# A change to a kernel

A Trainium2 kernel in Tile. Each change is traced through the code before it is run; then its result is given, and at the end why.

## The inputs

From the reference program:

~~~python
D_MODEL = 1024
BATCH = 1
SEQ = 128
DEPTH = 2
DEC_BATCH = 1
DEC_SEQ = 512
PAST_LEN = 128
GRID_W = 64
EPS = 1e-6
MLA_HEADS = 8
MLA_NOPE = 64
MLA_ROPE = 32
MLA_QK = MLA_NOPE + MLA_ROPE
MLA_V = 64
MLA_Q_RANK = 384
MLA_KV_RANK = 256
MLA_WIDTH = MLA_HEADS * MLA_V
ROPE_THETA = 10000.0
ATTN_BLOCK = 128
GDN_HEADS = 4
GDN_DK = 128
GDN_DV = 128
GDN_KW = GDN_HEADS * GDN_DK
GDN_VW = GDN_HEADS * GDN_DV
GDN_CHUNK = 64
CONV_W = 5
CM_GROUPS = 4
CM_CHUNK = 128
CM_WIDTH = 512
CM_GW = CM_WIDTH // CM_GROUPS
N_BRANCH = 3
BRANCH_W = 512
SPLIT_SIZES = (MLA_Q_RANK, MLA_KV_RANK, MLA_ROPE, MLA_WIDTH,
               2 * GDN_KW + GDN_VW, 2 * GDN_HEADS, 2 * GDN_HEADS, GDN_VW,
               CM_WIDTH, CM_WIDTH, CM_WIDTH, N_BRANCH * D_MODEL)
D_IN = sum(SPLIT_SIZES)
kernel_name = "hybrid_mla_gdn_chunkmlp_prefix_diffusion_step"
~~~

The reference program's inputs, by name, type and shape:

~~~text
x_prompt: float32 [1, 128, 1024]
x_sample: float32 [1, 512, 1024]
cache_ckv: float32 [1, 2, 128, 256]
cache_krope: float32 [1, 2, 128, 32]
state_gdn: float32 [1, 2, 2, 4, 128, 128]
c: float32 [1, 1024]
c_ctx: float32 [1024]
norm_g: float32 [2, 1024]
w_mod: float32 [2, 1024, 3072]
b_mod: float32 [2, 3072]
w_in: float32 [2, 1024, 7856]
q_a_norm: float32 [2, 384]
w_uq: float32 [2, 384, 768]
kv_a_norm: float32 [2, 256]
w_ukv: float32 [2, 256, 1024]
q_norm: float32 [2, 96]
k_norm: float32 [2, 96]
conv_w: float32 [2, 5, 1536]
a_log: float32 [2, 2, 4]
dt_bias: float32 [2, 2, 4]
gdn_onorm: float32 [2, 128]
cm_ln_g: float32 [2, 512]
cm_ln_b: float32 [2, 512]
w_s: float32 [2, 4, 128, 128]
b_s: float32 [2, 4, 128]
w_branch: float32 [2, 3, 512, 1024]
w_o: float32 [2, 1024, 1024]
~~~

## The kernel

This version passes the check below. Parts that the changes do not touch are left out, as marked.

~~~python
from contextlib import ExitStack
import concourse.bass as bass
import concourse.tile as tile
from concourse import mybir
from concourse._compat import with_exitstack
F32 = mybir.dt.float32
F32R = mybir.dt.float32r
I32 = mybir.dt.int32
AF = mybir.ActivationFunctionType
ALU = mybir.AluOpType
AX = mybir.AxisListType
PSUM = bass.MemoryType.PSUM
P = 128
NT = 640
NL = 512
HF = 320
KM = 8
DEPTH = 2
NB = {"G": 13, "V": 3, "qkv": 8, "C": 5, "D": 6, "ld": 1, "th": 4, "iv": 7, "Q": 8, "R": 12, "raw": 3, "hi": 3, "lo": 3}
EPS = 1e-6
HP = 100000
QK_SCALE = 96.0 ** -0.5
GELU_C = 0.7978845608028654
GELU_A = 0.044715
B_CQ, B_CKV, B_ZA, B_QKV, B_ZB, B_CU, B_CV, B_ZC, B_GL = 0, 3, 5, 9, 21, 25, 29, 33, 37
BLOCK_COLS = (
    [128 * j for j in range(3)]
    + [384 + 128 * j for j in range(2)]
    + [672 + 128 * j for j in range(4)]
    + [1184 + 128 * j for j in range(12)]
    + [2736 + 128 * j for j in range(4)]
    + [3248 + 128 * j for j in range(4)]
    + [3760 + 128 * j for j in range(4)]
    + [4272 + 128 * j for j in range(4)]
    + [4784 + 128 * j for j in range(24)]
)
class Kern:
    pass
@with_exitstack
def trunk_kernel(ctx: ExitStack, tc: tile.TileContext, a, o, depth=DEPTH, dump=None):
    nc = tc.nc
    V, S, G, PE = nc.vector, nc.scalar, nc.gpsimd, nc.tensor
    const = ctx.enter_context(tc.tile_pool(name="const", bufs=1))
    lay = ctx.enter_context(tc.tile_pool(name="lay", bufs=2))
    sb = ctx.enter_context(tc.tile_pool(name="sb", bufs=2))
    ps = ctx.enter_context(tc.tile_pool(name="ps", bufs=2, space=PSUM))
    uid = [0]
    def T(shape, tag, dt=F32, bufs=None, pool=None):
        uid[0] += 1
        kw = {} if bufs is None else {"bufs": bufs}
        return (pool or sb).tile(shape, dt, tag=tag, name=f"{tag}_{uid[0]}", **kw)
    def pdense():
        return T([P, 512], "dn", pool=ps, bufs=2)
    def pnorm():
        return T([P, 512], "p2", pool=ps, bufs=2)
    def p1():
        return T([P, 512], "mm", pool=ps, bufs=2)
    def p2():
        return T([P, 1024], "p2", pool=ps, bufs=2)
    def X(tag, shape, dt=F32):
        return T(shape, tag, dt, bufs=NB[tag])
    def rsqrt(v, y, w):
        V.tensor_scalar(w.bitcast(I32), v.bitcast(I32), 1, None, ALU.logical_shift_right)
        V.tensor_scalar(y.bitcast(I32), w.bitcast(I32), -1.0, float(0x5F3759DF), ALU.mult, ALU.add)
        for _ in range(3):
            V.tensor_tensor(w, v, y, ALU.mult)
            V.scalar_tensor_tensor(w, w, -0.5, y, ALU.mult, ALU.mult)
            V.scalar_tensor_tensor(y, w, 1.5, y, ALU.add, ALU.mult)
        return y
    def R(shape):
        return X("R", shape)
    def dbg(name, t):
        if dump and name in dump:
            nc.sync.dma_start(dump[name], t)
    def cload(name, shape):
        t = T(shape, "c_" + name, pool=const)
        nc.sync.dma_start(t, a[name])
        return t
    cc = cload("cc", [P, KM, 2])
    ident = cload("ident", [P, P])
    dram = ctx.enter_context(tc.tile_pool(name="dram", bufs=1, space=bass.MemoryType.DRAM))
    xt = [None] * KM
    xsrc = [a["xT"][:, k, :] for k in range(KM)]
    masks = T([P, 2, P], "c_masks", pool=const)
    LE, GE = range(2)
    ones = T([P, P], "c_ones", pool=const)
    V.memset(ones, 1.0)
    strict = T([P, 2, P], "c_strict", F32R, pool=const)
    m01 = T([P, 2], "c_m01", pool=const)
    halves = T([P, 2], "c_halves", pool=const)
    i16 = T([P, 16], "c_i16", pool=const)
    msk16 = T([P, 32], "c_msk16", pool=const)
    cos = T([P, 6, 32], "c_cos", pool=const)
    sin = T([P, 6, 32], "c_sin", pool=const)
    ropeT = T([P, NT], "c_ropeT", pool=const)
    s32 = T([P, KM, 32], "c_s32", pool=const)
    V.memset(s32, 0.0)
    cth = T([P, KM, 2], "c_cth", pool=const)
    S.activation(cth, cc, AF.Tanh, scale=0.5)
    V.scalar_tensor_tensor(cth, cth, 1.0, cc, ALU.add, ALU.mult)
    V.tensor_scalar(s32[:, :, 0:2], cth, 0.5, None, ALU.mult)
    def wload(src):
        w = X("raw", [P, 512])
        nc.sync.dma_start(w[:, 0 : src.shape[1]], src)
        return w
    def split_w(w, hi, lo):
        S.copy(hi, w)
        V.tensor_tensor(lo, w, hi, ALU.subtract)
    def wsplit(src, m=P):
        n = src.shape[1]
        w, hi, lo = wload(src), X("hi", [P, 512], F32R), X("lo", [P, 512], F32R)
        with tc.high_priority(HP):
            split_w(w[:, 0:n], hi[:, 0:n], lo[:, 0:n])
        return [(hi[:, c : c + m], lo[:, c : c + m]) for c in range(0, n, m)]
    def mm3(out, ah, al, bh, bl, start, stop):
        PE.matmul(out, ah, bh, start=start, stop=False)
        PE.matmul(out, ah, bl, start=False, stop=False)
        PE.matmul(out, al, bh, start=False, stop=stop)
    def dense(wk, xh, xl, evac, m=P):
        for hf in range(2):
            acc = pdense()
            cs = slice(hf * HF, hf * HF + HF)
            for k, (wh, wl) in enumerate(wk):
                mm3(acc[0:m, 0:HF], wh, wl, xh[k][:, cs], xl[k][:, cs], k == 0, k == len(wk) - 1)
            with tc.high_priority(HP):
                evac(acc[0:m, 0:HF], hf * HF, hf * HF + HF)
    class Mod:
        def __init__(self, l):
            self.l = l
            self.bm = T([P, 24], "bmod", pool=lay)
            nc.sync.dma_start(self.bm, a["b_mod"][l])
            self.ng = T([P, KM], "normg", pool=lay)
            nc.sync.dma_start(self.ng, a["norm_g"][l])
            self.raw = T([P, 24, 2], "mod", pool=lay)
            self.sc = T([P, KM, 2], "scale", pool=lay)
            self.gate = T([P, KM, 2], "gate", pool=lay)
        def group(self, g, psum=p2):
# ... lines 138 to 149 left out
            gs = slice(4 * g, 4 * g + 4)
            m = self.raw[:, gs, :]
            bc = lambda v: v.unsqueeze(2).broadcast_to([P, 4, 2])
            V.tensor_tensor(m, pm[:, 0:P].rearrange("p (q c) -> p q c", c=32)[:, :, 0:2], bc(self.bm[:, gs]), ALU.add)
# ... lines 154 to 159 left out
    STREAMS = ((0, NL, 0), (NL, NT, 1))
    def norm_add(k):
        if k == 0:
            nsum[0] = X("C", [P, NT])
        sq = nsum[0] if k == 0 else X("C", [P, NT])
        S.activation(sq, xt[k], AF.Square)
        if 0 < k < KM - 1:
            V.tensor_tensor(nsum[0], nsum[0], sq, ALU.add)
        return sq
# ... lines 169 to 182 left out
    def make_h(rs, md, k):
        n = X("qkv", [P, NT])
        hi = T([P, NT], f"hh{k}", F32R, bufs=1)
        lo = T([P, NT], f"hl{k}", F32R, bufs=1)
        for c0, c1, s in STREAMS:
            cs, shift = slice(c0, c1), md.raw[:, k, s : s + 1]
            V.scalar_tensor_tensor(n[:, cs], xt[k][:, cs], md.sc[:, k, s : s + 1], rs[:, cs], ALU.mult, ALU.mult)
            S.activation(hi[:, cs], n[:, cs], AF.Identity, bias=shift)
            V.scalar_tensor_tensor(lo[:, cs], n[:, cs], shift, hi[:, cs], ALU.add, ALU.subtract)
        return hi, lo
    def tanh2(psrc, tag="th"):
        t = X("th", [P, HF])
        S.activation(t, psrc, AF.Tanh, scale=0.5)
        return t
    def split2(f):
        hi = X("qkv", [P, NT], F32R)
        S.copy(hi, f)
        lo = X("qkv", [P, NT], F32R)
        V.tensor_tensor(lo, f, hi, ALU.subtract)
        return hi, lo
    def spill(t):
        uid[0] += 1
        d_ = dram.tile([P, NT], F32, tag=f"sp{uid[0]}", name=f"sp{uid[0]}")
        nc.sync.dma_start(d_, t)
        return d_
    mods = []
    nsum = [None]
    def layer(l, md, hh, hl, fill, early):
        K = Kern()
        def lvec(name, shape, src=None):
            t = T(shape, "l_" + name, pool=lay)
            nc.sync.dma_start(t, a[name][l] if src is None else src)
            return t
        def win(b, evac):
            wk = early.pop(b, None) or wsplit(a["w_in"][l, b, 0]) + wsplit(a["w_in"][l, b, 1])
            dense(wk, hh, hl, evac)
# ... lines 219 to 235 left out
        V.tensor_tensor(xa, tok[:, :, 32:40], bc58(dtb), ALU.add)
        ya = T([P, 5, 8], "g_ya", bufs=1)
        S.activation(ya, xa, AF.Abs)
        S.activation(ya, ya, AF.Exp, scale=-1.0)
        za = T([P, 5, 8], "g_za", bufs=1)
        V.tensor_scalar(za, ya, 2.0, None, ALU.add)
        V.reciprocal(za, za)
        V.tensor_tensor(za, za, ya, ALU.mult)
        z2 = T([P, 5, 8], "g_z2", bufs=1)
        V.tensor_tensor(z2, za, za, ALU.mult)
# ... lines 246 to 264 left out
        for j, m in enumerate((masks[:, LE, :], masks[:, GE, :], None, None, ones)):
            if m is not None:
                PE.matmul(pg[:, 40 * j : 40 * j + 40], m, gflat, start=True, stop=True)
            else:
                for n, part in enumerate((gh, gl)):
                    PE.matmul(pg[:, 40 * j : 40 * j + 40], strict[:, j - 2, :], part.rearrange("p a b -> p (a b)"), start=(n == 0), stop=(n == 1))
        E = T([P, 5, 5, 8], "g_E", bufs=1)
# ... lines 272 to 278 left out
        def conv_block(j, outs):
# ... lines 280 to 283 left out
            def evac(acc, c0, c1):
                if c0 == 0:
                    S.copy(buf[:, 2:322], acc)
                else:
                    S.copy(buf[:, 322:514], acc[:, 0:192])
                    S.copy(buf[:, 518:646], acc[:, 192:320])
# ... lines 290 to 292 left out
            for w in range(1, 5):
                V.scalar_tensor_tensor(cv, buf[:, w : w + 644], convw[:, j, w : w + 1], cv, ALU.mult, ALU.add)
            th = X("C", [P, 644])
            S.activation(th, cv, AF.Tanh, scale=0.5)
            V.scalar_tensor_tensor(outs[0], th[:, 0:512], 1.0, cv[:, 0:512], ALU.add, ALU.mult)
            V.scalar_tensor_tensor(outs[1], th[:, 516:644], 1.0, cv[:, 516:644], ALU.add, ALU.mult)
        brB = []
        def qkv_head(h):
            out = []
            for j in (h, 4 + h, 8 + h):
                t = X("qkv", [P, 5, P])
                conv_block(j, (t[:, 0:4, :], t[:, 4, :]))
                out.append(t)
            return out
        def gdn_head(h, qT, kT, vT):
# ... lines 308 to 360 left out
            Y = inverse(Bc, br2)
# ... lines 362 to 369 left out
            for d in range(2):
                s0 = T([P, P], "Q", bufs=NB["Q"])
                nc.sync.dma_start(s0, a["state"][l, d, h])
                st.append(s0)
            zdone = [0] * 5
            def vnew(d, t, rp):
                pvn = p1()
                PE.matmul(pvn[:, 0:P], Y[d][:, t, :], rp, start=True, stop=True)
                vs = None
                if t != (3, 0)[d]:
                    vs = X("Q", [P, P])
                    S.activation(vs, pvn[:, 0:P], AF.Copy, scale=res[:, d, t : t + 1])
                S.activation(vn[d][:, t, :], pvn[:, 0:P], AF.Copy, scale=br2[:, d, t : t + 1])
                return vs
            def att_out(t, acc_z):
                po = p1()
                PE.matmul(po[:, 0:P], at[0][:, t, :], vn[0][:, t, :], start=True, stop=False)
                PE.matmul(po[:, 0:P], at[1][:, t, :], vn[1][:, t, :], start=False, stop=True)
                if acc_z:
                    V.tensor_tensor(z[:, t, :], po[:, 0:P], z[:, t, :], ALU.add)
                else:
                    V.tensor_copy(z[:, t, :], po[:, 0:P])
            for d in range(2):
                vs = vnew(d, 4, vt[:, 4, :])
                pc = p1()
                PE.matmul(pc[:, 0:P], kt_[:, 4, :], vs, start=True, stop=True)
                sc_ = T([P, P], "Q", bufs=NB["Q"])
                S.copy(sc_, pc[:, 0:P])
                nc.sync.dma_start(o["new_state"][l, d, h], sc_)
            att_out(4, False)
            for step in range(4):
                for d in range(2):
                    t = step if d == 0 else 3 - step
                    col = 4 * d + h
                    pks = p1()
                    PE.matmul(pks[:, 0:P], kT[:, t, :], st[d], start=True, stop=True)
                    PE.matmul(pks[:, P : 2 * P], qT[:, t, :], st[d], start=True, stop=True)
                    rp = T([P, P], "Q", bufs=NB["Q"])
                    V.scalar_tensor_tensor(rp, pks[:, 0:P], nE[:, d, t, col : col + 1], vt[:, t, :], ALU.mult, ALU.add)
                    if zdone[t] == 0:
                        S.activation(z[:, t, :], pks[:, P : 2 * P], AF.Copy, scale=E[:, d, t, col : col + 1])
                    else:
                        V.scalar_tensor_tensor(z[:, t, :], pks[:, P : 2 * P], E[:, d, t, col : col + 1], z[:, t, :], ALU.mult, ALU.add)
                    vs = vnew(d, t, rp)
                    if step < 3:
                        pkv = p1()
                        PE.matmul(pkv[:, 0:P], kt_[:, t, :], vs, start=True, stop=True)
                        sn = T([P, P], "Q", bufs=NB["Q"])
                        V.scalar_tensor_tensor(sn, st[d], E[:, 4, t, col : col + 1], pkv[:, 0:P], ALU.mult, ALU.add)
                        st[d] = sn
# ... lines 420 to 422 left out
            ssz = T([P, 5], "ssz", bufs=2)
            junk = T([P, P], "Q", bufs=NB["Q"])
            for t in range(5):
                S.activation(junk, z[:, t, :], AF.Square, accum_out=ssz[:, t : t + 1])
# ... lines 427 to 445 left out
        def inverse(B, br2):
            u4 = lambda t_: t_.rearrange("p (d a) b -> p d a b", d=2)
            Br = X("iv", [P, 5, 32])
            for q in range(4):
                qs = slice(32 * q, 32 * q + 32)
                S.copy(Br[qs], B[qs, :, qs])
            D16 = X("iv", [P, 5, 16])
            V.tensor_scalar(D16, Br[:, :, 0:16], m01[:, 0:1], None, ALU.mult)
            V.scalar_tensor_tensor(D16, Br[:, :, 16:32], m01[:, 1:2], D16, ALU.mult, ALU.add)
            Bd, Bb = X("iv", [P, 10, 16]), X("iv", [P, 5, 16])
            V.tensor_tensor(Bb, D16, br2[:, 1, :].unsqueeze(2).broadcast_to([P, 5, 16]), ALU.mult)
            V.tensor_tensor(Bd[:, 0:5], D16, br2[:, 0, :].unsqueeze(2).broadcast_to([P, 5, 16]), ALU.mult)
            MIR = [16 * (j // 16) + 15 - j % 16 for j in range(32)]
            V.stream_shuffle(Bd[:, 5:10], Bb[:, :, 15::-1], MIR)
            Y16 = X("iv", [P, 10, 16])
            S.copy(Y16, i16.unsqueeze(1).broadcast_to([P, 10, 16]))
            for s in range(15):
                n = 15 - s
                sh = X("iv", [P, 10, 16])
                V.stream_shuffle(sh[:, :, 0:n], Bd[:, :, s + 1 : 16], [16 * (j // 16) + s for j in range(32)])
                V.tensor_tensor(sh[:, :, 0:n], sh[:, :, 0:n], Y16[:, :, s : s + 1].broadcast_to([P, 10, n]), ALU.mult)
                V.tensor_tensor(Y16[:, :, s + 1 : 16], Y16[:, :, s + 1 : 16], sh[:, :, 0:n], ALU.subtract)
            Ym = X("iv", [P, 5, 16])
            V.stream_shuffle(Ym, Y16[:, 5:10, 15::-1], MIR)
            L_, R_, Y2 = X("iv", [P, 5, 32]), X("iv", [P, 5, 32]), X("iv", [P, 10, 32])
            lo16, up16 = slice(0, 16), slice(16, 32)
            for dst, src, c in ((L_[:, :, lo16], Y16[:, 0:5], 0), (L_[:, :, up16], Ym, 1), (R_[:, :, lo16], Ym, 0), (R_[:, :, up16], Y16[:, 0:5], 1),
                                (Y2[:, 0:5, lo16], Y16[:, 0:5], 0), (Y2[:, 5:10, up16], Ym, 1)):
                S.activation(dst, src, AF.Copy, scale=m01[:, c : c + 1])
            LT = X("iv", [P, 5, 32])
# ... lines 476 to 478 left out
            V.scalar_tensor_tensor(brs, br2[:, 1, :], m01[:, 1:2], brs, ALU.mult, ALU.add)
            Bm = X("iv", [P, 5, 32])
            V.tensor_tensor(Bm, Br, msk16.unsqueeze(1).broadcast_to([P, 5, 32]), ALU.mult)
            V.tensor_tensor(Bm, Bm, brs.unsqueeze(2).broadcast_to([P, 5, 32]), ALU.mult)
            v32 = lambda p_: p_[:, 0:160].rearrange("p (a b) -> p a b", b=32)
            pa = p2()
            for t in range(5):
                for q in range(4):
                    qs = slice(32 * q, 32 * q + 32)
                    PE.matmul(pa[qs, 32 * t : 32 * t + 32], Bm[qs, t, :], LT[qs, t, :], start=True, stop=True, tile_position=(32 * q, 32 * q))
            t1 = X("iv", [P, 5, 32])
            S.copy(t1, v32(pa))
            pb = p2()
# ... lines 492 to 496 left out
            V.tensor_tensor(Y2[:, 5:10, lo16], R_[:, :, lo16], v32(pb)[:, :, lo16], ALU.subtract)
            Y2T = X("iv", [P, 10, 32])
            V.transpose(Y2T, Y2)
            V.tensor_tensor(u4(Y2T), u4(Y2T), br2.unsqueeze(3).broadcast_to([P, 2, 5, 32]), ALU.mult)
            Y = [X("G", [P, 5, P]), X("G", [P, 5, P])]
            for d in range(2):
                G.memset(Y[d], 0.0)
            YT = X("iv", [P, 5, 64])
            G.memset(YT, 0.0)
            for q in range(4):
                qs = slice(32 * q, 32 * q + 32)
                S.copy(Y[0][qs, :, qs], Y2[qs, 0:5])
                S.copy(Y[1][qs, :, qs], Y2[qs, 5:10])
                d = 0 if q < 2 else 1
                c = 32 * (q % 2)
                S.copy(YT[qs, :, c : c + 32], Y2T[qs, 5 * d : 5 * d + 5, :])
            pc = p2()
            for t in range(5):
                for b in range(2):
# ... lines 516 to 519 left out
                    PE.matmul(pc[s0, cs], B[s1, t, s0], Y2T[s1, 5 + t, :], start=True, stop=True, tile_position=(a1, a0))
            t2 = X("iv", [P, 5, 32])
            S.copy(t2, pc[:, 0:160].rearrange("p (a b) -> p a b", b=32))
            pd = p2()
# ... lines 524 to 544 left out
            for t in range(5):
                cs = slice(64 * t, 64 * t + 64)
                PE.matmul(pf[up_, cs], B[lo_, t, up_], YT[lo_, t, :], start=True, stop=True, tile_position=(0, 64))
                PE.matmul(pf[lo_, cs], B[up_, t, lo_], YT[up_, t, :], start=True, stop=True, tile_position=(64, 0))
            t3 = X("iv", [P, 5, 64])
            S.copy(t3, pf[:, 0:320].rearrange("p (a b) -> p a b", b=64))
            pg_ = p2()
# ... lines 552 to 558 left out
        def silu_block(b, tag):
            zt = X(tag, [P, NT])
            def evac(acc, c0, c1):
                th = tanh2(acc)
                V.scalar_tensor_tensor(zt[:, c0:c1], th, 1.0, acc, ALU.add, ALU.mult)
            win(b, evac)
            return zt
        def gelu_block(b, tag):
            gt_ = T([P, NT], tag, bufs=1)
            def evac(acc, c0, c1):
                q_ = X("th", [P, HF])
                S.activation(q_, acc, AF.Square)
                V.scalar_tensor_tensor(q_, q_, 1.0 / GELU_A, acc, ALU.add, ALU.mult)
                S.activation(q_, q_, AF.Tanh, scale=GELU_C * GELU_A)
                V.scalar_tensor_tensor(gt_[:, c0:c1], q_, 1.0, acc, ALU.add, ALU.mult)
            win(b, evac)
            return gt_
        heads = [qkv_head(0), qkv_head(1)]
        gd = [gdn_head(0, *heads[0])]
        next(gd[0])
        gd.append(gdn_head(1, *heads[1]))
        next(gd[1])
        next(gd[0])
        next(gd[0], None)
        gv = [gelu_block(B_CV + q, f"ya{q}") for q in range(4)]
        heads.append(qkv_head(2))
        gd.append(gdn_head(2, *heads[2]))
        next(gd[2])
        next(gd[1])
        next(gd[1], None)
        with tc.high_priority(HP):
            vnt = []
# ... lines 591 to 604 left out
            for t in range(5):
                V.tensor_scalar(vnt[t], vnt[t], mv[:, t, 0:1], lrs[:, t : t + 1], ALU.subtract, ALU.mult)
        cu = [gelu_block(B_CU + q, f"ya{4 + q}") for q in range(4)]
        heads.append(qkv_head(3))
        gd.append(gdn_head(3, *heads[3]))
        next(gd[3])
        next(gd[2])
        next(gd[2], None)
        brC = []
        wsT = X("C", [P, 4, P])
# ... lines 615 to 624 left out
        lngh = T([P, 4], "lngh", bufs=1)
        V.tensor_scalar(b2, b2, 0.5, None, ALU.mult)
        V.tensor_scalar(lngh, lng, 0.5, None, ALU.mult)
        for q in range(4):
            zc = silu_block(B_ZC + q, "D")
            V.tensor_tensor(cu[q], cu[q], zc, ALU.mult)
            for t0, t1 in ((0, 4), (4, 5)):
                n, cs = t1 - t0, slice(t0 * P, t1 * P)
                psv = pdense()
                for t in range(t0, t1):
                    PE.matmul(psv[:, (t - t0) * P : (t - t0 + 1) * P], vnt[t][:, q * P : (q + 1) * P], wsT[:, q, :], start=True, stop=True)
                sv = X("ld", [P, 4, P])
                V.scalar_tensor_tensor(sv[:, 0:n, :], psv[:, 0 : n * P].rearrange("p (a b) -> p a b", b=P), lngh[:, q : q + 1],
                                       b2[:, q, :].unsqueeze(1).broadcast_to([P, n, P]), ALU.mult, ALU.add)
                V.tensor_tensor(cu[q][:, cs], cu[q][:, cs], sv[:, 0:n, :].rearrange("p a b -> p (a b)"), ALU.mult)
            brC.append(cu[q])
        next(gd[3])
        next(gd[3], None)
        yacc = []
        left = [0]
        def mod_fill():
            if fill:
                next(fill[0])
                left[0] = 1 - left[0]
                if left[0] == 0:
                    fill.pop(0)
        def branch(n, brs):
            bh, bl = [], []
            for q, f in enumerate(brs):
                if n == 0:
                    mod_fill()
                if n < 2:
                    u = X("ld", [P, NT])
                    nc.sync.dma_start(u, f)
                    f = silu_block((B_ZA, B_ZB)[n] + q, "C")
                    V.tensor_tensor(f, f, u, ALU.mult)
                hi, lo = split2(f)
                bh.append(hi)
                bl.append(lo)
            for m in range(KM):
                if n == 0:
                    mod_fill()
                ga = {}
                def ev1(acc, c0, c1):
                    ga[c0] = X("th", [P, HF])
                    S.activation(ga[c0], acc, AF.Tanh, scale=0.5)
                win(B_GL + 8 * n + m, ev1)
                first = len(yacc) <= m
                if first:
                    yacc.append(T([P, NT], f"ya{m}", bufs=1))
                y = yacc[m]
                def ev2(acc, c0, c1):
                    if first:
                        V.scalar_tensor_tensor(y[:, c0:c1], ga[c0], 1.0, acc, ALU.add, ALU.mult)
                    else:
                        V.scalar_tensor_tensor(ga[c0], ga[c0], 1.0, acc, ALU.add, ALU.mult)
                        V.tensor_tensor(y[:, c0:c1], y[:, c0:c1], ga[c0], ALU.add)
                dense(wsplit(a["w_branch"][l, n, m]), bh, bl, ev2)
# ... lines 683 to 697 left out
        def lowrank(b0, n, norm, tag):
            his, los, sqs = [], [], []
            for j in range(n):
                hi = X("D" if n == 3 else "C", [P, NT], F32R)
                lo = X("D" if n == 3 else "C", [P, NT], F32R)
                sq = X("qkv", [P, NT])
                his.append(hi)
                los.append(lo)
                sqs.append(sq)
                def evac(acc, c0, c1):
                    S.activation(hi[:, c0:c1], acc, AF.Copy, scale=norm[:, j : j + 1])
                    V.scalar_tensor_tensor(lo[:, c0:c1], acc, norm[:, j : j + 1], hi[:, c0:c1], ALU.mult, ALU.subtract)
                    S.activation(sq[:, c0:c1], acc, AF.Square)
                    if tag == "ckv" and c0:
                        S.copy(ckvc[:, j, :], acc[:, 192:320])
# ... lines 713 to 718 left out
            return his, los, pss
        ckvc = T([P, 2, P], "iv", bufs=NB["iv"])
        cqh, cql, pss = lowrank(B_CQ, 3, qa, "cq")
        rqv = R([P, 5])
# ... lines 723 to 728 left out
        rkv = T([P, 6], "rkv", bufs=1)
# ... lines 730 to 736 left out
        pt = p1()
        cks = T([P, 2, P], "iv", bufs=NB["iv"])
        for j in range(2):
            V.tensor_scalar(cks[:, j, :], ckvc[:, j, :], kva[:, j : j + 1], None, ALU.mult)
            PE.transpose(pt[:, j * P : (j + 1) * P], cks[:, j, :], ident)
        nck = T([P, 256], "iv", bufs=NB["iv"])
        V.tensor_scalar(nck, pt[:, 0:256], rkv[:, 4:5], None, ALU.mult)
        nc.sync.dma_start(o["new_ckv"][l], nck)
        cch = T([P, 2, P], "iv", bufs=NB["iv"])
        nc.sync.dma_start(cch, a["cache_ckvT"][l])
        cchh = T([P, 2, P], "iv", F32R, bufs=NB["iv"])
        cchl = T([P, 2, P], "iv", F32R, bufs=NB["iv"])
        for j in range(2):
            S.copy(cchh[:, j, :], cch[:, j, :])
            V.tensor_tensor(cchl[:, j, :], cch[:, j, :], cchh[:, j, :], ALU.subtract)
        krt = T([P, 6, 32], "krt", bufs=1)
        V.tensor_copy(krt[:, 0:5, :], tok[:, :, 0:32])
        nc.sync.dma_start(krt[:, 5, :], a["cache_krope"][l])
        ksq = T([P, 6, 32], "ksq", bufs=1)
        V.tensor_tensor(ksq, krt, krt, ALU.mult)
        ssr = T([P, 6], "ssr", bufs=1)
        V.tensor_reduce(ssr, ksq, AX.X, ALU.add)
        V.tensor_scalar(ssr, ssr, 1.0 / 96, EPS, ALU.mult, ALU.add)
        krot = T([P, 6, 32], "krot", bufs=1)
        kv4 = krt.rearrange("p t (a b c) -> p (t a) b c", a=2, b=2)
        ko4 = ksq.rearrange("p t (a b c) -> p (t a) b c", a=2, b=2)
        V.tensor_tensor(krot, krt, kcos, ALU.mult)
        s4 = ksin.rearrange("p t (a b c) -> p (t a) b c", a=2, b=2)
        V.tensor_tensor(ko4[:, :, 0, :], kv4[:, :, 1, :], s4[:, :, 0, :], ALU.mult)
        V.tensor_tensor(ko4[:, :, 1, :], kv4[:, :, 0, :], s4[:, :, 1, :], ALU.mult)
        V.tensor_tensor(krot, krot, ksq, ALU.add)
        brA = []
        def awsplit(src, n):
            w, hi, lo = X("G", [P, 576]), X("G", [P, 576], F32R), X("G", [P, 576], F32R)
            nc.sync.dma_start(w[:, 0:n], src)
            split_w(w[:, 0:n], hi[:, 0:n], lo[:, 0:n])
            return hi, lo
        class Pair:
            pass
        h2 = lambda p_: p_.rearrange("p (a b) -> p a b", b=512)[:, :, 0:HF]
        n2 = lambda t_: t_.rearrange("p (a b) -> p a b", b=HF)
        def prep(hp, pr):
            pr.qT = []
            ss = R([P, 2, 5])
            sq = [X("G", [P, NT]), X("G", [P, NT])]
            for j in range(2):
                wuh, wul = awsplit(a["w_uq"][l, 2 * hp + j], 384)
                pq = p2()
                for hf in range(2):
                    cs = slice(hf * HF, hf * HF + HF)
                    for k in range(3):
                        ks = slice(k * P, (k + 1) * P)
                        mm3(pq[:, 512 * hf : 512 * hf + HF], wuh[:, ks], wul[:, ks], cqh[k][:, cs], cql[k][:, cs], k == 0, k == 2)
                qf, qh, ql = X("G", [P, NT]), X("G", [P, NT], F32R), X("G", [P, NT], F32R)
                V.scalar_tensor_tensor(n2(qf), h2(pq), qcol[:, 0:1], n2(ropeT), ALU.mult, ALU.mult)
                up, r0 = slice(64 * j, 64 * j + 64), slice(64 * j, 64 * j + 32)
                S.activation(n2(sq[0][up]), h2(pq)[0:64], AF.Square)
                S.activation(n2(sq[1][r0]), h2(pq)[64:96], AF.Square)
                V.tensor_tensor(sq[0][r0], sq[0][r0], sq[1][r0], ALU.add)
                S.copy(qh, qf)
                V.tensor_tensor(ql, qf, qh, ALU.subtract)
                pr.qT.append((qh, ql))
                if j == 0:
                    yield
            pss = p1()
            for t in range(5):
                PE.matmul(pss[:, 2 * t : 2 * t + 2], sq[0][:, t * P : (t + 1) * P], halves, start=True, stop=True)
            V.tensor_tensor(ss, pss[:, 0:10].rearrange("p (t j) -> p j t", j=2), rq2.unsqueeze(1).broadcast_to([P, 2, 5]), ALU.mult)
            V.tensor_scalar(ss, ss, EPS, None, ALU.add)
            rr = rsqrt(ss, R([P, 2, 5]), R([P, 2, 5]))
            pr.scl = T([P, 2, 5], "scl", bufs=2)
            V.scalar_tensor_tensor(pr.scl, rr, QK_SCALE, rq.unsqueeze(1).broadcast_to([P, 2, 5]), ALU.mult, ALU.mult)
            yield
            wkh, wkl = awsplit(a["w_ukv"][l, hp], 512)
            pr.Vt = X("G", [P, 5, 2, 64])
            pr.Vc = X("Q", [P, 2, 64])
            kn = [X("G", [P, 5, P]), X("G", [P, 5, P])]
            knc = X("iv", [P, 2, P])
            for u in range(3):
                pk = p1()
                for t in (2 * u, 2 * u + 1):
                    cs = slice(t * P, (t + 1) * P)
                    o_ = 256 * (t % 2)
                    for j in range(2):
                        js = slice(j * 256, (j + 1) * 256)
                        xh, xl = (ckh[j][:, cs], ckl[j][:, cs]) if t < 5 else (cchh[:, j, :], cchl[:, j, :])
                        mm3(pk[:, o_ : o_ + 256], xh, xl, wkh[:, js], wkl[:, js], j == 0, j == 1)
                p4 = pk.rearrange("p (t h c) -> p t h c", t=2, h=2)
                m = 2 if u < 2 else 1
                ts = slice(2 * u, 2 * u + m)
                for j in range(2):
                    S.copy(kn[j][:, ts, 0:64], p4[:, 0:m, j, 0:64])
                V.tensor_tensor(pr.Vt[:, ts], p4[:, 0:m, :, 64:128], rkv[:, ts].unsqueeze(2).unsqueeze(3).broadcast_to([P, m, 2, 64]), ALU.mult)
                if u == 2:
                    S.copy(knc[:, :, 0:64], p4[:, 1, :, 0:64])
                    S.copy(pr.Vc, p4[:, 1, :, 64:128])
            yield
            ss = R([P, 2, 6])
            for j in range(2):
                sq = X("G", [P, 6, 64])
                S.activation(sq[:, 0:5], kn[j][:, :, 0:64], AF.Square)
                S.activation(sq[:, 5], knc[:, j, 0:64], AF.Square)
                V.tensor_reduce(ss[:, j, :], sq, AX.X, ALU.add)
            bc26 = lambda v: v.unsqueeze(1).broadcast_to([P, 2, 6])
            V.tensor_tensor(ss, ss, bc26(rkv2), ALU.mult)
            V.tensor_tensor(ss, ss, bc26(ssr), ALU.add)
            rr = rsqrt(ss, R([P, 2, 6]), R([P, 2, 6]))
            rn = R([P, 2, 6])
            V.tensor_tensor(rn, rr, bc26(rkv), ALU.mult)
            V.tensor_tensor(knc[:, :, 0:64], knc[:, :, 0:64], rn[:, :, 5:6].broadcast_to([P, 2, 64]), ALU.mult)
            for e in range(2):
                es = slice(64 + 32 * e, 96 + 32 * e)
                V.tensor_tensor(knc[:, :, es], krot[:, 5:6, :].broadcast_to([P, 2, 32]), rr[:, :, 5:6].broadcast_to([P, 2, 32]), ALU.mult)
            pr.kT = []
            kch, kcl = X("iv", [P, 2, P], F32R), X("iv", [P, 2, P], F32R)
            pr.kTc = [(kch[:, j, :], kcl[:, j, :]) for j in range(2)]
            for j in range(2):
                V.tensor_tensor(kn[j][:, :, 0:64], kn[j][:, :, 0:64], rn[:, j, 0:5].unsqueeze(2).broadcast_to([P, 5, 64]), ALU.mult)
                V.tensor_tensor(kn[j][:, :, 64:128].rearrange("p t (e c) -> p t e c", e=2), krot[:, 0:5, :].unsqueeze(2).broadcast_to([P, 5, 2, 32]),
                                rr[:, j, 0:5].unsqueeze(2).unsqueeze(3).broadcast_to([P, 5, 2, 32]), ALU.mult)
                ptk = p2()
                for t in range(4):
                    PE.transpose(ptk[:, t * P : (t + 1) * P], kn[j][:, t, :], ident)
                PE.transpose(ptk[:, 512:640], knc[:, j, :], ident)
                PE.transpose(ptk[:, 640:768], kn[j][:, 4, :], ident)
                i_ = 4 * (hp % 2) + 2 * j
                kh, kl = T([P, NT], f"ya{i_}", F32R, bufs=1), T([P, NT], f"ya{i_ + 1}", F32R, bufs=1)
                for h_, l_, p_ in ((kh, kl, ptk[:, 0:640]), (kch[:, j, :], kcl[:, j, :], ptk[:, 640:768])):
                    S.copy(h_, p_)
                    V.tensor_tensor(l_, p_, h_, ALU.subtract)
                pr.kT.append((kh, kl))
            yield
        def softmax(src, pr, j, t, out, flat):
            with tc.high_priority(HP):
                mx = T([P, 1], "mx1", bufs=3)
                V.tensor_reduce(mx, src, AX.XY if len(src.shape) == 3 else AX.X, ALU.max)
                sc_ = pr.scl[:, j, t : t + 1]
                V.scalar_tensor_tensor(mx, mx, -1.0, sc_, ALU.mult, ALU.mult)
                ls = T([P, 1], "ls1", bufs=3)
                S.activation(out, src, AF.Exp, scale=sc_, bias=mx[:, 0:1], accum_out=ls[:, 0:1])
                V.reciprocal(ls, ls)
                V.tensor_scalar(flat, flat, ls[:, 0:1], None, ALU.mult)
        def latent_tile(pr, qt):
            qs = slice(qt * P, (qt + 1) * P)
            PT = []
            for j in range(2):
                psS = p2()
                for u, (a_, b_) in enumerate(((0, 0), (0, 1), (1, 0))):
                    w = pr.qT[j][a_][:, qs]
                    for hf in range(2):
                        PE.matmul(psS[:, 512 * hf : 512 * hf + HF], w, pr.kT[j][b_][:, hf * HF : hf * HF + HF], start=(u == 0), stop=(u == 2))
                pp = X("V", [P, NT])
                softmax(h2(psS), pr, j, qt, n2(pp), pp)
                pst = p2()
                for kt in range(5):
                    PE.transpose(pst[:, kt * P : (kt + 1) * P], pp[:, kt * P : (kt + 1) * P], ident)
                pT = X("V", [P, 5, P])
                S.copy(pT.rearrange("p a b -> p (a b)"), pst[:, 0:640])
                PT.append(pT)
            po = p1()
            for kt in range(5):
                for e in range(2):
                    es = slice(64 * e, 64 * e + 64)
                    PE.matmul(po[es, 0:P], pr.Vt[:, kt, e, :] if kt < 4 else pr.Vc[:, e, :], PT[e][:, kt, :],
                              start=(kt == 0), stop=(kt == 4), tile_position=(0, 64 * e))
            S.copy(pr.oa[:, qs], po[:, 0:P])
        def context_tile(pr):
            psc = p1()
            for j in range(2):
                qc = [v[:, NL:NT] for v in pr.qT[j]]
                mm3(psc[:, j * P : (j + 1) * P], qc[0], qc[1], pr.kTc[j][0], pr.kTc[j][1], True, True)
            pc = X("iv", [P, 2, P])
            for j in range(2):
                softmax(psc[:, j * P : (j + 1) * P], pr, j, 4, pc[:, j, :], pc[:, j, :])
            ptc = p1()
            for j in range(2):
                PE.transpose(ptc[:, j * P : (j + 1) * P], pc[:, j, :], ident)
            pcT = X("iv", [P, 2, P])
            S.copy(pcT, ptc[:, 0:256].rearrange("p (h c) -> p h c", h=2))
            po = p1()
            for e in range(2):
                es = slice(64 * e, 64 * e + 64)
                PE.matmul(po[es, 0:128], pr.Vt[:, 4, e, :], pcT[:, e, :], start=True, stop=True, tile_position=(0, 64 * e))
            S.copy(pr.oa[:, 512:640], po[:, 0:128])
        pairs = [Pair() for _ in range(4)]
        for _ in prep(0, pairs[0]):
            pass
        for hp in range(4):
            pr = pairs[hp]
            pr.oa = X("G", [P, NT])
            nxt = prep(hp + 1, pairs[hp + 1]) if hp < 3 else iter(())
            for qt in range(4):
                latent_tile(pr, qt)
                if qt == 1:
                    context_tile(pr)
                next(nxt, None)
            brA.append(spill(pr.oa))
        branch(2, brC)
        branch(1, brB)
        branch(0, brA)
        yh, yl = [], []
        for k in range(KM):
            hi_ = T([P, NT], f"hh{k}", F32R, bufs=1)
            S.copy(hi_, yacc[k])
            lo_ = T([P, NT], f"hl{k}", F32R, bufs=1)
            V.tensor_tensor(lo_, yacc[k], hi_, ALU.subtract)
            yh.append(hi_)
            yl.append(lo_)
        last = l == depth - 1
        for m in range(KM):
            wk = wsplit(a["w_o"][l, m, 0]) + wsplit(a["w_o"][l, m, 1])
            xo = X("ld", [P, NT])
            nc.sync.dma_start(xo, xsrc[m])
            xn = T([P, NT], f"ya{m}", bufs=1)
            def evac(acc, c0, c1):
                cuts = ((0, c1, 0),) if c0 == 0 else ((c0, NL, 0), (NL, c1, 1))
                for b0, b1, s in cuts:
                    V.scalar_tensor_tensor(xn[:, b0:b1], acc[:, b0 - c0 : b1 - c0], md.gate[:, m, s : s + 1], xo[:, b0:b1], ALU.mult, ALU.add)
            dense(wk, yh, yl, evac)
            if last:
                nc.sync.dma_start(o["y"][:, m, :], xn)
            else:
                xt[m] = xn
                xsrc[m] = spill(xn)
                sq = norm_add(m)
        return None if last else sq
    for k in range(KM):
        xt[k] = T([P, NT], f"ya{k}", bufs=1)
        nc.sync.dma_start(xt[k], a["xT"][:, k, :])
    mods.append(Mod(0))
    def mod_group(l, g):
        yield from mods[l].group(g)
    def late_constants():
        for name, t in (("masks", masks), ("m01", m01), ("halves", halves), ("i16", i16), ("msk16", msk16), ("cos", cos), ("sin", sin), ("ropeT", ropeT)):
            nc.sync.dma_start(t, a[name])
        sload = X("G", [P, 2, P])
        nc.sync.dma_start(sload, a["strict"])
        S.copy(strict, sload)
        mods.extend(Mod(l) for l in range(1, depth))
    for k in range(KM):
        sq = norm_add(k)
    hs = []
    for half in range(2):
        if half:
            early = {"small": wsplit(a["w_small"][0], 48)}
        for n, _ in enumerate(zip(mods[0].group(half), mods[0].group(2 + half, pdense))):
            if half == 0 and n == 0:
                rs = norm_end(sq)
        hs += [make_h(rs, mods[0], k) for k in range(4 * half, 4 * half + 4)]
    for l in range(depth):
        fill = [] if l else [mod_group(0, g) for g in (4, 5)]
        if l + 1 < depth:
            fill += [mod_group(l + 1, g) for g in range(4)]
        sq = layer(l, mods[l], [h[0] for h in hs], [h[1] for h in hs], fill, early)
        if l + 1 < depth:
            rs = norm_end(sq)
            for g in (4, 5):
                for _ in mods[l + 1].group(g):
                    pass
            hs = [make_h(rs, mods[l + 1], k) for k in range(KM)]
def shape_constants(np):
    p = np.arange(128)
    f = lambda x: np.ascontiguousarray(x, dtype=np.float32)
    le = p[:, None] <= p[None, :]
    masks = np.stack([le, le.T], 1)
    strict = np.stack([p[:, None] > p[None, :], p[:, None] < p[None, :]], 1)
    low = (p % 32) < 16
    m01 = np.stack([low, ~low], 1)
    i16 = (p[:, None] % 16) == np.arange(16)[None, :]
    c32 = np.arange(32)
    msk16 = low[:, None] ^ (c32 < 16)[None, :]
    inv = np.float32(10000.0) ** (-np.arange(8, dtype=np.float32) / np.float32(8))
    tok = np.arange(512)
    ang = np.stack([(tok // 64).astype(np.float32)[:, None] * inv, (tok % 64).astype(np.float32)[:, None] * inv], 1)
    cs, sn = np.cos(ang), np.sin(ang)
    cos = np.stack([cs, cs], 2).reshape(4, 128, 32)
    sin = np.stack([-sn, sn], 2).reshape(4, 128, 32)
    ropeT = np.concatenate([np.ones((64, 640))] + [np.concatenate([t.reshape(512, 32).T, np.full((32, 128), v)], 1) for t, v in ((cos, 1.0), (sin, 0.0))], 0)
    cos = np.concatenate([cos, np.ones((2, 128, 32))], 0).transpose(1, 0, 2)
    sin = np.concatenate([sin, np.zeros((2, 128, 32))], 0).transpose(1, 0, 2)
    return {"ident": f(np.eye(128)), "masks": f(masks), "strict": f(strict), "m01": f(m01), "halves": f((p[:, None] < 64) == np.array([True, False])), "i16": f(i16), "msk16": f(msk16),
            "cos": f(cos), "sin": f(sin), "ropeT": f(ropeT)}
def lay_out(np, x):
    f = np.ascontiguousarray
    L = DEPTH
    A = {k: np.asarray(v) for k, v in x.items()}
    d = shape_constants(np)
    toks = np.concatenate([A["x_sample"][0], A["x_prompt"][0]], 0)
    d["xT"] = f(toks.T.reshape(8, 128, 640).transpose(1, 0, 2))
    d["cc"] = f(np.stack([A["c"][0], A["c_ctx"]], 1).reshape(8, 128, 2).transpose(1, 0, 2))
    d["w_mod"] = f(A["w_mod"].reshape(L, 8, 128, 6, 512).transpose(0, 3, 1, 2, 4))
    d["b_mod"] = f(A["b_mod"].reshape(L, 24, 128).transpose(0, 2, 1))
    d["norm_g"] = f(A["norm_g"].reshape(L, 8, 128).transpose(0, 2, 1))
    w = A["w_in"]
    cols = np.concatenate([np.arange(s, s + 128) for s in BLOCK_COLS])
    d["w_in"] = f(w[:, :, cols].reshape(L, 2, 4, 128, len(BLOCK_COLS), 128).transpose(0, 4, 1, 3, 2, 5)).reshape(L, len(BLOCK_COLS), 2, 128, 512)
    small = np.concatenate([w[:, :, 640:672], w[:, :, 2720:2736]], 2)
    d["w_small"] = f(small.reshape(L, 8, 128, 48).transpose(0, 2, 1, 3)).reshape(L, 128, 384)
    swap = np.concatenate([np.arange(8, 16), np.arange(0, 8), np.arange(24, 32), np.arange(16, 24)])
    hc = np.concatenate([np.arange(96), 64 + swap])
    d["w_uq"] = f(A["w_uq"].reshape(L, 3, 128, 8, 96)[..., hc].transpose(0, 3, 2, 1, 4)).reshape(L, 8, 128, 384)
    d["w_ukv"] = f(A["w_ukv"].reshape(L, 2, 128, 4, 256).transpose(0, 3, 2, 1, 4)).reshape(L, 4, 128, 512)
    d["w_branch"] = f(A["w_branch"].reshape(L, 3, 4, 128, 8, 128).transpose(0, 1, 4, 3, 2, 5)).reshape(L, 3, 8, 128, 512)
    d["w_o"] = f(A["w_o"].reshape(L, 2, 4, 128, 8, 128).transpose(0, 4, 1, 3, 2, 5)).reshape(L, 8, 2, 128, 512)
    d["q_a_norm"] = f(A["q_a_norm"].reshape(L, 3, 128).transpose(0, 2, 1))
    d["kv_a_norm"] = f(A["kv_a_norm"].reshape(L, 2, 128).transpose(0, 2, 1))
    d["q_col"] = f(A["q_norm"][:, hc, None])
    d["k_col"] = f(np.concatenate([A["k_norm"][:, 0:64], np.ones((L, 64), np.float32)], 1)[:, :, None])
    d["kn_rope"] = f(A["k_norm"][:, 64:96])
    d["conv_w"] = f(A["conv_w"].reshape(L, 5, 12, 128).transpose(0, 3, 2, 1))
    d["a_log"] = f(A["a_log"].reshape(L, 8))
# ... lines 1048 to 1057 left out
OUTS = {"y": (128, 8, 640), "new_ckv": (2, 128, 256), "new_krope": (2, 128, 32), "new_state": (2, 2, 4, 128, 128)}
def kernel(**inputs):
# ... lines 1060 to 1064 left out
    a = {k: nc.dram_tensor(f"in_{k}", v.shape, mybir.dt.from_np(v.dtype), kind="ExternalInput").ap() for k, v in arrays.items()}
    o = {k: nc.dram_tensor(f"out_{k}", s, F32, kind="ExternalOutput").ap() for k, s in OUTS.items()}
# ... lines 1067 to 1078 left out
~~~

## The check

Each version is built for the chip and then run in the instruction-level simulator with its race detector on. The run must end, and the outputs must be finite and agree with the reference within bounds. A version can fail by a data race, a semaphore race, a deadlock, NaN or inf, wrong values, a read of memory that it has not written, or a refusal by the build. The simulator fills memory that was never written with NaN and refuses most reads of bytes that still belong to an earlier tile. Tile gives a tile its slot at its first write; tiles of one tag take their slots in the order in which the code first writes them, while other ready work may be reordered; a deadlock over slots is found when the kernel is built.

## Change 1, to the kernel above

~~~diff
--- before.py
+++ after.py
@@ -16,7 +16,7 @@
 HF = 320
 KM = 8
 DEPTH = 2
-NB = {"G": 13, "V": 3, "qkv": 8, "C": 5, "D": 6, "ld": 1, "th": 4, "iv": 7, "Q": 8, "R": 12, "raw": 3, "hi": 3, "lo": 3}
+NB = {'G': 14, 'V': 3, 'qkv': 8, 'C': 5, 'D': 6, 'ld': 1, 'th': 4, 'iv': 5, 'Q': 8, 'R': 12, 'raw': 3, 'hi': 3, 'lo': 3}
 EPS = 1e-6
 HP = 100000
 QK_SCALE = 96.0 ** -0.5
~~~

### Trace

1. One hunk, one line: the `NB` dictionary.
 - `"G"` goes from 13 to 14. The tag's largest visible tile is `[P, NT]` F32, 2560 bytes per partition.
 - `"iv"` goes from 7 to 5. It serves every `X("iv", ...)` in `inverse`, plus `ckvc`, `cks`, `nck`, `cch`, `cchh`, `cchl`, `knc`, `kch`, `kcl`, `pc` and `pcT`. Its largest visible tiles are `[P, 10, 32]` and `[P, 5, 64]`, 1280 bytes each.
 - The other entries keep their values. No PSUM tag, shape, index or hand-written semaphore moves.

2. Space. G grows by 2560 bytes and iv shrinks by 2 × 1280 = 2560 bytes, a net of 0 on the visible shapes. The build meets the same total as before, so there is no space refusal.

3. G at 14. Does an extra slot remove a needed wait? `X` reads `NB[tag]`, and reuse waits follow from the slots that Tile hands out. One more slot only delays reuse. No code line indexes a slot by number, so this entry is harmless.

4. iv at 5, start of `inverse`. The tiles in first-write order:
 - `S.copy(Br[qs], ...)` takes one slot. `Br` is read by both `D16` lines and again far below in `V.tensor_tensor(Bm, Br, msk16...)`.
 - `D16`, then `Bb` (written before `Bd`), then `Bd`. Live: Br, D16, Bb, Bd = 4.
 - `D16` ends with the `Bd[:, 0:5]` write, and `Bb` ends with `V.stream_shuffle(Bd[:, 5:10], Bb...)`. Live: Br, Bd = 2.

5. The elimination loop. `Y16` makes 3 live.
 - s = 0: `sh` makes 4, and it dies at the `Y16[:, :, s + 1 : 16]` subtraction.
 - s = 7: the new `sh` takes the fifth slot or a freed one.
 - s = 14: n = 1, the same pattern.
 - After the loop `Bd` has no further reader. Live: Br, Y16 = 2. Five slots carry this part.

6. `Ym` is written from `Y16[:, 5:10, 15::-1]`. Live: Br, Y16, Ym = 3. The six-entry loop over `(dst, src, c)` follows:
 - entries 1 and 2 write `L_` from Y16 and Ym: L_ takes slot 4;
 - entries 3 and 4 write `R_` from Ym and Y16: R_ takes slot 5;
 - entry 5 writes `Y2[:, 0:5, lo16]` from `Y16[:, 0:5]`: Y2 needs a sixth slot.

7. Can any of the five be released before the first write of `Y2`?
 - `Y16`: entry 5 itself reads it. No.
 - `Ym`: entry 6 reads it to write `Y2[:, 5:10, up16]`. No.
 - `R_`: `V.tensor_tensor(Y2[:, 5:10, lo16], R_[:, :, lo16], v32(pb)...)` reads it and writes Y2. No.
 - `Br`: its last reader writes `Bm`, an iv tile whose first write comes after Y2's in code order, so Bm cannot take a slot first. No.
 - `L_`: its readers are on lines left out (476 to 478 or 492 to 496). Any reader filling `LT`, declared immediately after the loop, writes an iv tile that also queues behind Y2. Nothing printed reads L_ earlier, since the loop is fully printed from its declaration to the `LT` declaration.

8. Could reordering free L_ by itself? Its release depends on its later readers. The visible code declares `LT` from tag iv right after the loop and uses it in `PE.matmul(pa[...], Bm[qs, t, :], LT[qs, t, :], ...)`. The omitted lines before `Bm` are where LT has to be filled. The name and the data flow point to L_ as its source, though that line is not shown. Its slot comes after Y2's, so moving ready work forward does not help.

9. The earlier setting, checked against the same count. At Y2 the live set is Br, Y16, Ym, L_, R_, Y2 = 6 of 7. Y16 and Ym then die, LT and Bm make 6, and progress continues. The need for six at entry 5 therefore agrees with 7 working and 5 failing.

10. Does the run reach this point? `inverse` is called in `gdn_head` (`Y = inverse(Bc, br2)`), which `next(gd[0])` and its followers drive in layer 0. No condition skips it. Other iv users, such as `ckvc` and `knc`, are coded later in the layer and are met after the cycle.

11. Weighing. G and space are clean, and Tile would still place the waits, so neither a race nor a stale read is created. The fault is the slot cycle at `Y2`: five live iv tiles, each kept by work that needs Y2 or an iv tile behind it. It holds on every schedule and should be found while the kernel is built. The forecast is a deadlock over slots; the only unseen link is the reader of `L_`.

Verdict before the run: it deadlocks (chance of passing: 3 in 100).

### Result

The version deadlocked.

~~~text
DeadlockException: Deadlock detected!
Tile rkv_3174_16102 (needed by I-16103, InstMemset from kernel.py::730) is waiting for a slot of tag 'rkv' of pool 'sb' (bufs=1); all of that tag's slots are held by rkv_1061_5190.
Tile lngh_2933_14912 (needed by I-14914, InstTensorScalarPtr from kernel.py::627) is waiting for a slot of tag 'lngh' of pool 'sb' (bufs=1); all of that tag's slots are held by lngh_820_4000.
Tile G_452_2291 (needed by I-2293, InstActivation from kernel.py::313) is waiting for a slot of tag 'G' of pool 'sb' (bufs=14); all of that tag's slots are held by G_218_1113, G_229_1158, G_230_1168, G_231_1169, G_235_1192, G_241_1219, G_252_1264, G_253_1274, G_254_1275, G_258_1298, G_290_1443, G_291_1444, G_450_2279, G_451_2280.
Tile iv_282_1379 (needed by I-1384, InstActivation from kernel.py::474) is waiting for a slot of tag 'iv' of pool 'sb' (bufs=5); all of that tag's slots are held by iv_259_1300, iv_263_1313, iv_279_1375, iv_280_1377, iv_281_1378.
Tile qkv_657_3273 (needed by I-3351, InstTensorScalarPtr from kernel.py::297) is waiting for a slot of tag 'qkv' of pool 'sb' (bufs=8); all of that tag's slots are held by qkv_141_608, qkv_153_688, qkv_177_848, qkv_189_928, qkv_413_2038, qkv_425_2118, qkv_437_2198, qkv_645_3193.
Tile C_815_3987 (needed by I-3988, InstDMACopy from kernel.py::617) is waiting for a slot of tag 'C' of pool 'sb' (bufs=5); all of that tag's slots are held by C_667_3343, C_668_3349, C_679_3423, C_680_3429, C_814_3985.
Tile hi_856_4178 (needed by I-4180, InstTensorCopy from kernel.py::107) is waiting for a slot of tag 'hi' of pool 'sb' (bufs=3); all of that tag's slots are held by hi_838_4089, hi_841_4095, hi_853_4172.
Tile raw_1003_4803 (needed by I-4804, InstDMACopy from kernel.py::104) is waiting for a slot of tag 'raw' of pool 'sb' (bufs=3); all of that tag's slots are held by raw_855_4176, raw_867_4253, raw_870_4259.
[cut]
~~~

## Trying a fix

Steps 6 and 7 found it: iv_282 is `Y2`; iv_259, iv_263, iv_279, iv_280 and iv_281 are `Br`, `Y16`, `Ym`, `L_` and `R_`. The `'iv': 5` entry sets it off. One of these must leave iv; `R_` can take G's added slot.

~~~diff
--- before.py
+++ after.py
@@ -468,5 +468,5 @@
             Ym = X("iv", [P, 5, 16])
             V.stream_shuffle(Ym, Y16[:, 5:10, 15::-1], MIR)
-            L_, R_, Y2 = X("iv", [P, 5, 32]), X("iv", [P, 5, 32]), X("iv", [P, 10, 32])
+            L_, R_, Y2 = X("iv", [P, 5, 32]), X("G", [P, 5, 32]), X("iv", [P, 10, 32])
             lo16, up16 = slice(0, 16), slice(16, 32)
             for dst, src, c in ((L_[:, :, lo16], Y16[:, 0:5], 0), (L_[:, :, up16], Ym, 1), (R_[:, :, lo16], Ym, 0), (R_[:, :, up16], Y16[:, 0:5], 1),
~~~

At `Y2`, iv now holds `Br`, `Y16`, `Ym`, `L_` and `Y2`, exactly 5. `knc`, `kch` and `kcl` beside `cchh` and `cchl` also make 5. G worked with 13, so one extra short-lived tile fits in 14. `R_` takes 640 bytes of an existing larger slot, so space stays unchanged. The remaining risk is an iv tile on a left-out line, or a second reader of `L_`; passing is likely. Chance of passing: 87 in 100.

The patched version passed the check.

The run confirms that five iv slots suffice once `R_` lives in G; it does not test 14 G slots alone, and the patched version was not run on a chip. The patch cures the slot cycle and keeps both new counts. It gives up one G slot's room while `R_` lives. "One of these must leave iv" is too strong: a sixth iv slot also meets the count at `Y2`, at 1280 more bytes whose room is not printed. Left-out lines were named as a risk.

## Why change 1 failed

The deciding rule is stated by the check: a tile takes its slot at its first write, and tiles of one tag do so in code order. A later iv tile therefore cannot go ahead of `Y2` to free a holder. The kernel before the change has the same `inverse` lines; its seven `iv` slots protected them.

On a chip. The build stops while the instructions are being ordered, so no program exists and nothing reaches a chip.

The trace in hindsight. The forecast of a deadlock was right. Steps 6 and 7 decided it and hold. Step 8 inferred the reader of `L_` from left-out lines; the message confirms that `L_` still held its slot but does not show that reader. Step 9's count of 6 at `Y2` holds on the printed lines. Its second count of 6 is not shown by them: it keeps `L_` live after `LT` is filled, although step 8 takes `L_` as the source of `LT`, and it leaves out any iv tile that lines 476 to 478 may take. Step 10 places the fault in `inverse`, as the message does, though the yields of `gdn_head` are not printed. The patched version passed with `"G": 14` and `"iv": 5`, which agrees with step 2 on space; the verdict of step 3 on `"G": 14` alone was not run.

To carry over. When a change lowers a tag's slot count, list that tag's tiles in first-write order and find the largest set whose remaining readers need a tile of that tag not yet written; that set plus the new tile must fit the count.
